# Two-layer modulated network: gated convolution, then three-rate dilated attention, final norm

A Trainium2 kernel in Tile, and a series of changes to it. Each change is traced through the code, then its result is given.

The kernel turns the conditioning vector into modulation columns, some of them during the convolution layer, and runs a gated convolution layer in two halves of the sequence, a dilated attention layer with three rates over eight heads, and a final normalised projection. In `gemm`, float32 matrix products are formed from a high and a low part of each operand, as three matmuls accumulated in PSUM. Attention runs as a software pipeline: `stream(t)` issues score, exchange, value-load, scale, transpose and apply stages at fixed lags, with `LAG + 1` slots for the probability tiles. Intermediate results pass through DRAM tiles such as `x1_d`, `q_d` and `y_d`. Tile derives the semaphores from the tile accesses, and pools opened and released in turn on the left and right sides share SBUF.

## The inputs

The reference program's inputs, by name, type and shape:

~~~text
x: float32 [1, 2048, 1024]
c: float32 [1, 1024]
norm_g: float32 [2, 1024]
w_mod: float32 [2, 1024, 3072]
b_mod: float32 [2, 3072]
conv_w_in: float32 [1, 1024, 4096]
conv_k: float32 [1, 3, 1024]
conv_w_out: float32 [1, 1024, 1024]
dil_w_in: float32 [1, 1024, 8192]
dil_w_out: float32 [1, 1024, 1024]
swa_w_in: float32 [0, 1024, 2560]
swa_sink: float32 [0, 16]
swa_w_out: float32 [0, 1024, 1024]
diff_w_in: float32 [0, 1024, 4096]
diff_lambda: float32 [0, 4, 64]
diff_subln_g: float32 [0, 128]
diff_w_out: float32 [0, 1024, 1024]
final_g: float32 [1024]
~~~

## The kernel

This version passes the check below.

~~~python
import concourse.bass as bass
import concourse.tile as tile
from concourse import mybir
from concourse.masks import make_identity
F32 = mybir.dt.float32
F32R = mybir.dt.float32r
AF = mybir.ActivationFunctionType
ALU = mybir.AluOpType
AX = mybir.AxisListType
PSUM = bass.MemoryType.PSUM
DRAM = bass.MemoryType.DRAM
P = 128
S = 2048
D = 1024
KT = D // P
CH = 512
NCH = S // CH
NH = 8
NG = 3
RATES = (1, 4, 16)
EPS = 1e-6
SCALE = 128.0 ** -0.5
C_C, C_G, C_FG, C_B, C_K, C_END = 0, 8, 24, 32, 80, 104
def build(tc, nc, a):
    V, SC, G, PE, SY = nc.vector, nc.scalar, nc.gpsimd, nc.tensor, nc.sync
    const = tc.alloc_tile_pool(name="const", bufs=1)
    dram = tc.alloc_tile_pool(name="dram", bufs=1, space=DRAM)
    x1_d = [dram.tile([P, KT, CH], F32, name=f"x1_d{c}") for c in range(NCH)]
    q_d = [[dram.tile([P, S], F32, name=f"q_d{h}_{g}") for g in range(NG)] for h in range(NH)]
    k_d = [[dram.tile([P, S], F32, name=f"k_d{h}_{g}") for g in range(NG)] for h in range(NH)]
    z_d = [dram.tile([P, S], F32, name=f"z_d{h}") for h in range(NH)]
    v_d = [dram.tile([S, P], F32, name=f"v_d{h}") for h in range(NH)]
    y_d = [dram.tile([P, S], F32, name=f"y_d{h}") for h in range(NH)]
    st_d = [dram.tile([2, NG, S], F32, name=f"st_d{h}") for h in range(NH)]
    al_d = [dram.tile([NG, S], F32, name=f"al_d{h}") for h in range(NH)]
    sm = const.tile([P, C_END], F32, name="sm")
    SY.dma_start(out=sm, in_=a["small"])
    ident = const.tile([P, P], F32, name="ident")
    make_identity(nc, ident)
    ones = const.tile([P, P], F32, name="ones")
    V.memset(ones, 1.0)
    sc = const.tile([P, KT], F32, name="sc")
    SC.activation(out=sc, in_=sm[:, C_C:C_C + KT], func=AF.Silu)
    mod = const.tile([P, 48], F32, name="mod")
    amul = const.tile([P, 2 * KT], F32, name="amul")
    tl = const.tile([P, KT], F32, name="tl")
    ps_mm = tc.alloc_tile_pool(name="ps_mm", bufs=7, space=PSUM)
    ps_s = tc.alloc_tile_pool(name="ps_s", bufs=1, space=PSUM)
    def mod_cols(pool, layer, j0, bufs, kb, on_pe=False):
        n = 4 * P
        ps = ps_mm.tile([P, CH], F32, name="mm")
        acc = pool.tile([P, n], F32, name="macc", bufs=1)
        row = ps_mm.tile([P, CH], F32, name="mm") if on_pe else None
        for k0 in range(0, KT, kb):
            w = pool.tile([P, kb, n], F32, name="mw", bufs=bufs)
            SY.dma_start(out=w, in_=a["w_mod"][layer, k0 * P:(k0 + kb) * P, j0 * P:j0 * P + n]
                         .rearrange("(k p) n -> p k n", p=P))
            for i in range(kb):
                kt = k0 + i
                if on_pe:
                    PE.matmul(row[0:1, :], sc[:, kt:kt + 1], w[:, i, :], start=kt == 0, stop=kt == KT - 1)
                elif kt == 0:
                    V.tensor_scalar(out=acc, in0=w[:, i, :], scalar1=sc[:, 0:1], scalar2=None, op0=ALU.mult)
                else:
                    V.scalar_tensor_tensor(out=acc, in0=w[:, i, :], scalar=sc[:, kt:kt + 1], in1=acc,
                                           op0=ALU.mult, op1=ALU.add)
        col = layer * 24 + j0
        if on_pe:
            SC.copy(out=acc[0:1, :], in_=row[0:1, :])
            for j in range(4):
                PE.transpose(out=ps[:, j:j + 1], in_=acc[0:1, j * P:(j + 1) * P], identity=ident[0:1, 0:1])
            V.tensor_tensor(out=mod[:, col:col + 4], in0=ps[:, 0:4],
                            in1=sm[:, C_B + col:C_B + col + 4], op=ALU.add)
        else:
            for j in range(4):
                PE.transpose(out=ps[:, j * P:(j + 1) * P], in_=acc[:, j * P:(j + 1) * P], identity=ident)
            V.tensor_reduce(out=mod[:, col:col + 4], in_=ps.rearrange("p (j k) -> p j k", k=P),
                            op=ALU.add, axis=AX.X)
            V.tensor_tensor(out=mod[:, col:col + 4], in0=mod[:, col:col + 4],
                            in1=sm[:, C_B + col:C_B + col + 4], op=ALU.add)
        if 8 <= j0 < 16:
            o = layer * KT + j0 - 8
            V.scalar_tensor_tensor(out=amul[:, o:o + 4], in0=mod[:, col:col + 4], scalar=1.0,
                                   in1=sm[:, C_G + o:C_G + o + 4], op0=ALU.add, op1=ALU.mult)
    def load_w(w, raws, src, j0=0, eng=None):
        n = 1024 // src.shape[-1]
        for k0 in range(0, KT, n):
            raw = raws.tile([P, n, src.shape[-1]], F32, name="wraw", bufs=2)
            sl = slice(k0, k0 + n)
            cl = slice(j0, j0 + src.shape[-1])
            SY.dma_start(out=raw, in_=src[:, sl, :])
            SC.copy(out=w[:, 0, sl, cl], in_=raw)
            (eng or G).tensor_tensor(out=w[:, 1, sl, cl], in0=raw, in1=w[:, 0, sl, cl].bitcast(F32), op=ALU.subtract)
    def load_pair(wpool, s0, s1=None, eng=None):
        w = wpool.tile([P, 2, KT, 2 * P], F32R, name="w", bufs=2)
        load_w(w, wpool, s0)
        if s1 is not None:
            load_w(w, wpool, s1, P, eng)
        return w
    def gemm(ps, lhs, rhs, kts=range(KT), start=True, stop=True):
        n = len(kts)
        for i, kt in enumerate(kts):
            for j, (l, r) in enumerate(((0, 0), (0, 1), (1, 0))):
                PE.matmul(ps, lhs(l, kt), rhs(r, kt), start=start and i == 0 and j == 0,
                          stop=stop and i == n - 1 and j == 2)
    def w_of(w, j=0):
        return lambda l, kt: w[:, l, kt, j * P:(j + 1) * P]
    def h_of(slot, lo=0, n=None):
        hi = lo + (n or slot.shape[-1])
        return lambda r, kt: slot[:, r, kt, lo:hi]
    def split(hi, lo, src):
        SC.copy(out=hi, in_=src)
        V.tensor_tensor(out=lo, in0=src, in1=hi.bitcast(F32), op=ALU.subtract)
    def rstd_pe(pool, xs, n):
        ps = ps_s.tile([P, CH], F32, name="ss")
        for kt, x in enumerate(xs):
            sq = pool.tile([P, CH], F32, name="sq", bufs=2)[:, 0:n]
            SC.activation(out=sq, in_=x, func=AF.Square)
            PE.matmul(ps[:, 0:n], ones, sq, start=kt == 0, stop=kt == KT - 1)
        return rstd_ps(pool, ps, n)
    def rstd_of(pool, acc, n, rpool=None, rname="rstd"):
        ps = ps_s.tile([P, CH], F32, name="ss")
        PE.matmul(ps[:, 0:n], ones, acc[:, 0:n], start=True, stop=True)
        return rstd_ps(pool, ps, n, rpool, rname)
    def rstd_ps(pool, ps, n, rpool=None, rname="rstd"):
        var = pool.tile([P, CH], F32, name="var", bufs=1)[:, 0:n]
        r = (rpool or pool).tile([P, CH], F32, name=rname, bufs=1)[:, 0:n]
        V.tensor_scalar(out=var, in0=ps[:, 0:n], scalar1=1.0 / D, scalar2=EPS, op0=ALU.mult, op1=ALU.add)
        SC.activation(out=r, in_=var, func=AF.Sqrt)
        V.reciprocal(out=r, in_=r)
        V.scalar_tensor_tensor(out=var, in0=var, scalar=-0.5, in1=r, op0=ALU.mult, op1=ALU.mult)
        V.tensor_tensor(out=var, in0=var, in1=r, op=ALU.mult)
        V.scalar_tensor_tensor(out=r, in0=var, scalar=1.5, in1=r, op0=ALU.add, op1=ALU.mult)
        return r
    class SumSq:
        def __init__(self, pool, n, name="acc", bufs=1):
            self.pool, self.n = pool, n
            self.acc = pool.tile([P, CH], F32, name=name, bufs=bufs)[:, 0:n]
            self.first = True
        def add(self, x):
            if self.first:
                SC.activation(out=self.acc, in_=x, func=AF.Square)
                self.first = False
                return
            sq = self.pool.tile([P, CH], F32, name="sq", bufs=1)[:, 0:self.n]
            SC.activation(out=sq, in_=x, func=AF.Square)
            V.tensor_tensor(out=self.acc, in0=self.acc, in1=sq, op=ALU.add)
    def modulate(slot, xs, r, layer):
        for kt in range(KT):
            x = xs(kt) if callable(xs) else xs[kt]
            o = layer * KT + kt
            am = amul[:, o:o + 1]
            sh = mod[:, layer * 24 + kt:layer * 24 + kt + 1]
            hi, lo = slot[:, 0, kt, :], slot[:, 1, kt, :]
            if kt % 2 == 0:
                V.scalar_tensor_tensor(out=x, in0=x, scalar=am, in1=r, op0=ALU.mult, op1=ALU.mult)
                SC.activation(out=hi, in_=x, func=AF.Identity, bias=sh)
                V.scalar_tensor_tensor(out=lo, in0=x, scalar=sh, in1=hi.bitcast(F32), op0=ALU.add, op1=ALU.subtract)
            else:
                G.tensor_tensor(out=x, in0=x, in1=r, op=ALU.mult)
                V.tensor_scalar(out=x, in0=x, scalar1=am, scalar2=sh, op0=ALU.mult, op1=ALU.add)
                SC.copy(out=hi, in_=x)
                G.tensor_tensor(out=lo, in0=x, in1=hi.bitcast(F32), op=ALU.subtract)
    def load_x1(pool, src, bufs):
        x = pool.tile([P, CH], F32, name="xk", bufs=bufs)[:, 0:src.shape[-1]]
        SY.dma_start(out=x, in_=src)
        return x
    def load_xs(pool, src, o, n, bufs):
        return [load_x1(pool, src[:, kt, o:o + n], bufs) for kt in range(KT)]
    def norm(pool, slot, xs, layer):
        n = slot.shape[-1]
        s = SumSq(pool, n)
        for x in xs:
            s.add(x)
        modulate(slot, xs, rstd_of(pool, s.acc, n), layer)
    wp = tc.alloc_tile_pool(name="wp", bufs=2, side="right")
    hp = tc.alloc_tile_pool(name="hA", bufs=1, side="right")
    st = tc.alloc_tile_pool(name="st", bufs=1)
    NA = 342
    hA = []
    xs0 = load_xs(st, a["x"], 0, NA, 16)
    r0 = rstd_pe(st, xs0, NA)
    mod_cols(st, 0, 0, 3, 2)
    mod_cols(st, 0, 8, 3, 2, True)
    wA = [load_pair(wp, a["w0"][0], a["w0"][1])]
    mod_cols(st, 0, 4, 3, 2)
    mod_cols(st, 0, 12, 3, 2, True)
    for i in range(3):
        s = hp.tile([P, 2, KT, NA], F32R, name=f"hA{i}")
        if i == 0:
            modulate(s, xs0, r0, 0)
        else:
            xs0 = load_xs(st, a["x"], i * NA, NA, 16)
            modulate(s, xs0, rstd_pe(st, xs0, NA), 0)
        hA.append(s)
    st.release()
    yp = tc.alloc_tile_pool(name="yp", bufs=2)
    bgs = iter([(0, 16), (0, 20), (1, 0), (1, 4), (1, 8), (1, 12), (1, 16), (1, 20)])
    def in_proj(half, hs, ys):
        lp = tc.alloc_tile_pool(name=f"l0{half}", bufs=2)
        T0 = 0 if half == 0 else S // 2
        n_in = [s.shape[-1] for s in hs]
        tot = sum(n_in)
        for e in range(KT):
            t = lp.tile([P, 1028], F32, name="t")
            if half == 0:
                V.memset(t[:, 0:1], 0.0)
                w = wA.pop() if wA else load_pair(wp, a["w0"][4 * e], a["w0"][4 * e + 1])
            else:
                V.tensor_copy(out=t[:, 0:1], in_=tl[:, e:e + 1])
                V.memset(t[:, tot + 1:tot + 2], 0.0)
                w = load_pair(wp, a["w0"][4 * e], a["w0"][4 * e + 1])
            o = 0
            for s, n in zip(hs, n_in):
                pc = ps_mm.tile([P, CH], F32, name="mm")[:, 0:n]
                gemm(pc, w_of(w, 0), h_of(s))
                px = ps_mm.tile([P, CH], F32, name="mm")[:, 0:n]
                gemm(px, w_of(w, 1), h_of(s))
                cg = lp.tile([P, CH], F32, name="cg")[:, 0:n]
                SC.copy(out=cg, in_=pc)
                V.tensor_tensor(out=t[:, 1 + o:1 + o + n], in0=px, in1=cg, op=ALU.mult)
                o += n
            if half == 0:
                V.tensor_copy(out=tl[:, e:e + 1], in_=t[:, S // 2:S // 2 + 1])
            w = load_pair(wp, a["w0"][4 * e + 2], a["w0"][4 * e + 3])
            o = 0
            for s, n in zip(hs, n_in):
                n = min(n, S // 2 - o)
                pz = ps_mm.tile([P, CH], F32, name="mm")[:, 0:n]
                gemm(pz, w_of(w, 0), h_of(s, 0, n))
                pb = ps_mm.tile([P, CH], F32, name="mm")[:, 0:n]
                gemm(pb, w_of(w, 1), h_of(s, 0, n))
                u = lp.tile([P, CH], F32, name="u")[:, 0:n]
                SC.activation(out=u, in_=pz, func=AF.Silu)
                V.tensor_tensor(out=u, in0=pb, in1=u, op=ALU.mult)
                cv = lp.tile([P, CH], F32, name="cv")[:, 0:n]
                kc = [sm[:, C_K + q * KT + e:C_K + q * KT + e + 1] for q in range(3)]
                SC.activation(out=cv, in_=t[:, o:o + n], func=AF.Copy, scale=kc[0])
                V.scalar_tensor_tensor(out=cv, in0=t[:, o + 1:o + 1 + n], scalar=kc[1], in1=cv,
                                       op0=ALU.mult, op1=ALU.add)
                V.scalar_tensor_tensor(out=cv, in0=t[:, o + 2:o + 2 + n], scalar=kc[2], in1=cv,
                                       op0=ALU.mult, op1=ALU.add)
                V.tensor_tensor(out=cv, in0=cv, in1=u, op=ALU.mult)
                for c in range(2):
                    lo, hi = max(o, c * CH), min(o + n, (c + 1) * CH)
                    if lo < hi:
                        sl = slice(lo - c * CH, hi - c * CH)
                        split(ys[c][:, 0, e, sl], ys[c][:, 1, e, sl], cv[:, lo - o:hi - o])
                o += n
            if e % 2:
                mod_cols(lp, *next(bgs), 2, 1)
        lp.release()
    def y_tile():
        return yp.tile([P, 2, KT, CH], F32R, name="y")
    rp = tc.alloc_tile_pool(name="rp", bufs=1)
    ys = [y_tile(), y_tile()]
    in_proj(0, hA, ys)
    hp.release()
    def wo0(pd):
        return load_pair(wp, a["wo0"][2 * pd], a["wo0"][2 * pd + 1], V)
    hp = tc.alloc_tile_pool(name="hB", bufs=2, side="right")
    op = tc.alloc_tile_pool(name="oA", bufs=1)
    hB = []
    ss = [SumSq(op, CH, f"acc{c}") for c in range(2)]
    for pd in range(KT // 2):
        w = wo0(pd)
        for c in range(2):
            for j in range(2):
                d = 2 * pd + j
                x = op.tile([P, CH], F32, name="xo", bufs=2)
                SY.dma_start(out=x, in_=a["x"][:, d, c * CH:(c + 1) * CH])
                ps = ps_mm.tile([P, CH], F32, name="mm")
                gemm(ps, w_of(w, j), h_of(ys[c]))
                V.scalar_tensor_tensor(out=x, in0=ps, scalar=mod[:, 16 + d:17 + d], in1=x,
                                       op0=ALU.mult, op1=ALU.add)
                SY.dma_start(out=x1_d[c][:, d, :], in_=x)
                ss[c].add(x)
        if pd < 2:
            s = hp.tile([P, 2, KT, CH], F32R, name="hB")
            norm(op, s, load_xs(op, a["x"], (pd + 2) * CH, CH, 9), 0)
            hB.append(s)
    r01 = [rstd_of(op, ss[c].acc, CH, rp, f"r{c}") for c in range(2)]
    op.release()
    ys = [y_tile(), y_tile()]
    in_proj(1, hB, ys)
    hp.release()
    hp = tc.alloc_tile_pool(name="hC", bufs=2, side="right")
    op = tc.alloc_tile_pool(name="oB", bufs=1)
    h1 = {}
    XB = 12
    w = None
    for c in (2, 3):
        xs = load_xs(op, a["x"], c * CH, CH, XB)
        ss = SumSq(op, CH, bufs=2)
        pds = range(KT // 2) if c == 2 else range(KT // 2 - 1, -1, -1)
        keep = {} if c == 2 else keep
        for i, pd in enumerate(pds):
            w = keep.pop(pd) if pd in keep else wo0(pd)
            if c == 2 and pd >= KT // 2 - 2:
                keep[pd] = w
            for j in range(2):
                d = 2 * pd + j
                ps = ps_mm.tile([P, CH], F32, name="mm")
                gemm(ps, w_of(w, j), h_of(ys[c - 2]))
                V.scalar_tensor_tensor(out=xs[d], in0=ps, scalar=mod[:, 16 + d:17 + d], in1=xs[d],
                                       op0=ALU.mult, op1=ALU.add)
                SY.dma_start(out=x1_d[c][:, d, :], in_=xs[d])
                ss.add(xs[d])
            if c == 2 and i in (0, 2):
                cc = i // 2
                h1[cc] = hp.tile([P, 2, KT, CH], F32R, name="hC")
                modulate(h1[cc], lambda kt: load_x1(op, x1_d[cc][:, kt, :], XB), r01[cc], 1)
        r = rstd_of(op, ss.acc, CH)
        h1[c] = y_tile()
        modulate(h1[c], xs, r, 1)
    def z_part(w, pr, cs):
        for c in cs:
            for j in range(2):
                ps = ps_mm.tile([P, CH], F32, name="mm")
                gemm(ps, w_of(w, j), h_of(h1[c]))
                zs = op.tile([P, CH], F32, name="xk", bufs=XB)
                SC.activation(out=zs, in_=ps, func=AF.Silu)
                SY.dma_start(out=z_d[2 * pr + j][:, c * CH:(c + 1) * CH], in_=zs)
    wz = [load_pair(wp, a["wz"][0], a["wz"][1]), load_pair(wp, a["wz"][2], a["wz"][3])]
    z_part(wz[0], 0, (0, 1, 2))
    z_part(wz[1], 1, (0, 1, 2))
    z_part(wz[0], 0, (3,))
    z_part(wz[1], 1, (3,))
    for pr in (2, 3):
        z_part(load_pair(wp, a["wz"][2 * pr], a["wz"][2 * pr + 1]), pr, range(NCH))
    op.release()
    rp.release()
    l1 = tc.alloc_tile_pool(name="l1", bufs=1)
    cos = l1.tile([P, S], F32, name="cos")
    sin = l1.tile([P, S], F32, name="sin")
    SY.dma_start(out=cos, in_=a["cos"])
    SY.dma_start(out=sin, in_=a["sin"])
    l1v = tc.alloc_tile_pool(name="l1v", bufs=1)
    for p in range(NCH):
        w = load_pair(wp, a["wv"][p])
        for c in range(NCH):
            vt = l1v.tile([P, 4, 2 * P], F32, name="vt", bufs=2)
            for tb in range(0, 4, 2):
                ps = ps_mm.tile([P, CH], F32, name="mm")
                for j in range(2):
                    gemm(ps[:, j * 2 * P:(j + 1) * 2 * P], h_of(h1[c], (tb + j) * P, P),
                         lambda l, kt: w[:, l, kt, :])
                SC.copy(out=vt[:, tb:tb + 2, :].rearrange("p t n -> p (t n)"), in_=ps)
            for j in range(2):
                SY.dma_start(out=v_d[2 * p + j][c * CH:(c + 1) * CH, :].rearrange("(t q) e -> q t e", q=P),
                             in_=vt[:, :, j * P:(j + 1) * P])
    l1v.release()
    l1r = tc.alloc_tile_pool(name="l1r", bufs=2)
    for hd in range(NH):
        for g in range(NG):
            r = RATES[g]
            n = CH // r
            u = (hd * NG + g) * 2
            w = load_pair(wp, a["wqk"][u], a["wqk"][u + 1])
            Rs = [l1r.tile([P, S], F32, name=f"R{j}", bufs=1) for j in range(2)]
            for c in (3, 2, 0, 1):
                cs = slice(c * CH, (c + 1) * CH)
                for j in range(2):
                    ps = ps_mm.tile([P, CH], F32, name="mm")
                    gemm(ps, w_of(w, j), h_of(h1[c]))
                    sw = l1r.tile([P, CH], F32, name="sw", bufs=1)
                    SC.copy(out=sw[0:64], in_=ps[64:128])
                    SC.copy(out=sw[64:128], in_=ps[0:64])
                    m1 = l1r.tile([P, CH], F32, name="m1", bufs=1)
                    V.tensor_tensor(out=m1, in0=ps, in1=cos[:, cs], op=ALU.mult)
                    G.tensor_tensor(out=sw, in0=sw, in1=sin[:, cs], op=ALU.mult)
                    V.tensor_tensor(out=Rs[j].rearrange("p (r j) -> p j r", r=r)[:, c * n:(c + 1) * n, :],
                                    in0=m1.rearrange("p (j r) -> p j r", r=r),
                                    in1=sw.rearrange("p (j r) -> p j r", r=r), op=ALU.add)
            SY.dma_start(out=q_d[hd][g], in_=Rs[0])
            SY.dma_start(out=k_d[hd][g], in_=Rs[1])
    l1r.release()
    l1.release()
    yp.release()
    hp.release()
    wp.release()
    ps_s.release()
    ps_mm.release()
    LAG = 37
    UN = 24
    mk = tc.alloc_tile_pool(name="mk", bufs=1)
    sl2 = tc.alloc_tile_pool(name="sl2", bufs=1, side="right")
    qkp = tc.alloc_tile_pool(name="qkp", bufs=2)
    at = tc.alloc_tile_pool(name="at", bufs=2, side="right")
    ps_t = tc.alloc_tile_pool(name="ps_t", bufs=3, space=PSUM)
    ps_o = tc.alloc_tile_pool(name="ps_o", bufs=2, space=PSUM)
    ps_q = tc.alloc_tile_pool(name="ps_q", bufs=3, space=PSUM, side="right")
    mask = mk.tile([P, 7 * P], F32, name="mask")
    SY.dma_start(out=mask, in_=a["mask"])
    NB = (16, 4, 1)
    stats, qk, prs, als, vts, zts, Os, po_now, aqs, pts = {}, {}, {}, {}, {}, {}, {}, {}, {}, {}
    def block(g, b):
        res, i = divmod(b, NB[g])
        base = res * (S // RATES[g])
        if g == 2:
            return base, [(base, b)], 6 * P
        last = S // RATES[g] - P
        vi = i if g == 0 else 4 * i + res
        step = 1 if g == 0 else 4
        chunks = [(base + max(0, i * P - 64), vi), (base + min(last, i * P + 64), vi + step)]
        return base + i * P, chunks, (2 if i == 0 else 4 if i == NB[g] - 1 else 0) * P
    def load_qk(hd, g, u):
        if u == 0:
            qk[hd, g] = [qkp.tile([P, S], F32, name=n) for n in ("q", "k")]
            SY.dma_start(out=qk[hd, g][0], in_=q_d[hd][g])
            SY.dma_start(out=qk[hd, g][1], in_=k_d[hd][g])
    def pass1(hd, g, u):
        if u == 0 and g == 0:
            stats[hd] = at.tile([P, NG, 2, 16], F32, name="stat")
        q, k = qk[hd, g]
        stat = stats[hd]
        pq = ps_q.tile([P, 2, 2 * P], F32, name="pq")
        pr = at.tile([P, 2, 2 * P], F32, name="pr", bufs=LAG + 1)
        prs[hd, g, u] = pr
        for j in range(2):
            b = 2 * u + j
            q0, chunks, mcol = block(g, b)
            n = len(chunks) * P
            if n == P or chunks[1][0] - chunks[0][0] == P:
                PE.matmul(pq[:, j, 0:n], q[:, q0:q0 + P], k[:, chunks[0][0]:chunks[0][0] + n], start=True, stop=True)
            else:
                for ci, (kk, _) in enumerate(chunks):
                    PE.matmul(pq[:, j, ci * P:(ci + 1) * P], q[:, q0:q0 + P], k[:, kk:kk + P], start=True, stop=True)
            V.tensor_tensor_reduce(out=pr[:, j, 0:n], in0=pq[:, j, 0:n], in1=mask[:, mcol:mcol + n],
                                   scale=-SCALE, scalar=3.0e38, op0=ALU.add, op1=ALU.min,
                                   accum_out=stat[:, g, 0, b:b + 1])
            SC.activation(out=pr[:, j, 0:n], in_=pr[:, j, 0:n], func=AF.Exp, scale=-1.0,
                          bias=stat[:, g, 0, b:b + 1], accum_out=stat[:, g, 1, b:b + 1])
    def exchange_a(hd):
        stat = stats.pop(hd)
        pst = ps_t.tile([P, 2, 2, P], F32, name="pt").rearrange("p a b q -> p (a b q)")
        PE.transpose(out=pst[0:96, 0:P], in_=stat.rearrange("p g s b -> p (g s b)"), identity=ident)
        sT = at.tile([96, P], F32, name="aQ", bufs=1)
        SC.copy(out=sT[0:32].rearrange("p (r a) -> p r a", r=16),
                in_=pst[0:32, 0:P].rearrange("p (a r) -> p r a", r=16))
        SC.copy(out=sT[32:64].rearrange("p (b a) -> p b a", b=4),
                in_=pst[32:64, 0:P].rearrange("p (a b) -> p b a", b=4))
        SC.copy(out=sT[64:96], in_=pst[64:96, 0:P])
        for s_ in range(2):
            SY.dma_start(out=st_d[hd][s_, 0].rearrange("(r i a) -> i r a", r=16, a=8),
                         in_=sT[16 * s_:16 * s_ + 16].rearrange("p (r a) -> p r a", r=16))
            for res in range(4):
                p0 = 32 + 16 * s_ + 4 * res
                SY.dma_start(out=st_d[hd][s_, 1].rearrange("(b r i a) -> r i b a", b=4, r=4, a=32)[res],
                             in_=sT[p0:p0 + 4].rearrange("p (b a) -> p b a", b=4))
            SY.dma_start(out=st_d[hd][s_, 2].rearrange("(r a) -> r a", a=P), in_=sT[64 + 16 * s_:64 + 16 * s_ + 16])
    def exchange_b(hd):
        al = at.tile([P, 2, NG, 16], F32, name="al", bufs=1)
        SY.dma_start(out=al, in_=st_d[hd].rearrange("s g (q t) -> q s g t", t=16))
        nm = at.tile([P, 16], F32, name="nm", bufs=1)
        V.tensor_tensor(out=nm, in0=al[:, 0, 0, :], in1=al[:, 0, 1, :], op=ALU.min)
        V.tensor_tensor(out=nm, in0=nm, in1=al[:, 0, 2, :], op=ALU.min)
        ex = at.tile([P, NG, 16], F32, name="ex", bufs=1)
        for g in range(NG):
            V.tensor_tensor(out=ex[:, g, :], in0=nm, in1=al[:, 0, g, :], op=ALU.subtract)
        SC.activation(out=ex, in_=ex, func=AF.Exp)
        V.tensor_tensor(out=al[:, 1], in0=al[:, 1], in1=ex, op=ALU.mult)
        V.tensor_tensor(out=nm, in0=al[:, 1, 0, :], in1=al[:, 1, 1, :], op=ALU.add)
        V.tensor_tensor(out=nm, in0=nm, in1=al[:, 1, 2, :], op=ALU.add)
        V.reciprocal(out=nm, in_=nm)
        for g in range(NG):
            V.tensor_tensor(out=ex[:, g, :], in0=ex[:, g, :], in1=nm, op=ALU.mult)
        SY.dma_start(out=al_d[hd].rearrange("g (q t) -> q g t", t=16), in_=ex)
    def exchange_c(hd):
        aT = at.tile([16, NG, P], F32, name="aT", bufs=1)
        SY.dma_start(out=aT[:, 0, :].rearrange("p (r a) -> p r a", r=16),
                     in_=al_d[hd][0].rearrange("(r i a) -> i r a", r=16, a=8))
        for res in range(4):
            SY.dma_start(out=aT[4 * res:4 * res + 4, 1, :].rearrange("p (b a) -> p b a", b=4),
                         in_=al_d[hd][1].rearrange("(b r i a) -> r i b a", b=4, r=4, a=32)[res])
        SY.dma_start(out=aT[:, 2, :], in_=al_d[hd][2].rearrange("(r a) -> r a", a=P))
        aQ = at.tile([16, 2, P], F32, name="aQ", bufs=1)
        V.tensor_copy(out=aQ[:, 0, :].rearrange("p (a r) -> p r a", r=16),
                      in_=aT[:, 0, :].rearrange("p (r a) -> p r a", r=16))
        V.tensor_copy(out=aQ[:, 1, :].rearrange("p (a b) -> p b a", b=4),
                      in_=aT[:, 1, :].rearrange("p (b a) -> p b a", b=4))
        aqs[hd] = (aQ, aT)
    def exchange_d(hd):
        aQ, aT = aqs.pop(hd)
        pa = ps_t.tile([P, 2, 2, P], F32, name="pt").rearrange("p a b q -> p (a b q)")
        for g in range(NG):
            PE.transpose(out=pa[:, 16 * g:16 * g + 16], in_=aQ[:, g, :] if g < 2 else aT[:, 2, :],
                         identity=ident[0:16, 0:16])
        als[hd] = at.tile([P, NG * 16], F32, name="alq")
        V.tensor_copy(out=als[hd], in_=pa[:, 0:48])
    def load_v(hd, g, u):
        if u:
            return
        vt = at.tile([P, 20, P], F32, name="v")
        vd = v_d[hd]
        if g == 0:
            SY.dma_start(out=vt[:, 0, :], in_=vd[0:P, :])
            SY.dma_start(out=vt[:, 1:16, :], in_=vd[64:S - 64, :].rearrange("(j q) e -> q j e", q=P))
            SY.dma_start(out=vt[:, 16, :], in_=vd[S - P:S, :])
        elif g == 1:
            va = vt.rearrange("p (j c) e -> p j (c e)", c=4)
            SY.dma_start(out=va[:, 0, :], in_=vd[0:4 * P, :].rearrange("(q c) e -> q (c e)", c=4))
            SY.dma_start(out=va[:, 1:4, :], in_=vd[256:S - 256, :].rearrange("(j q c) e -> q j (c e)", q=P, c=4))
            SY.dma_start(out=va[:, 4, :], in_=vd[S - 4 * P:S, :].rearrange("(q c) e -> q (c e)", c=4))
        else:
            SY.dma_start(out=vt[:, 0:16, :], in_=vd.rearrange("(q c) e -> q c e", c=16))
        vts[hd, g] = vt
    def scale(hd, g, u):
        pr, al = prs[hd, g, u], als[hd]
        n = P if g == 2 else 2 * P
        for j in range(2):
            b = 2 * u + j
            eng = G if j == 0 and u % 2 == 0 else V
            eng.tensor_scalar(out=pr[:, j, 0:n], in0=pr[:, j, 0:n], scalar1=al[:, 16 * g + b:16 * g + b + 1],
                              scalar2=None, op0=ALU.mult)
    def flip(hd, g, u):
        pr = prs.pop((hd, g, u))
        pt = ps_t.tile([P, 2, 2, P], F32, name="pt")
        nc_ = 1 if g == 2 else 2
        for j in range(2):
            for ci in range(nc_):
                PE.transpose(out=pt[:, j, ci, :], in_=pr[:, j, ci * P:(ci + 1) * P], identity=ident)
        ptS = at.tile([P, 2, 2, P], F32, name="ptS", bufs=3)
        if u % 3 == 0:
            V.tensor_copy(out=ptS[:, :, 0:nc_, :], in_=pt[:, :, 0:nc_, :])
        else:
            SC.copy(out=ptS[:, :, 0:nc_, :], in_=pt[:, :, 0:nc_, :])
        pts[hd, g, u] = ptS
    def apply(hd, g, u):
        if u == 0 and g == 0:
            Os[hd] = at.tile([P, S], F32, name="O")
        if u == 0 and g == 2:
            zts[hd] = at.tile([P, S], F32, name="zt", bufs=1)
            SY.dma_start(out=zts[hd], in_=z_d[hd])
        vt, ptS = vts[hd, g], pts.pop((hd, g, u))
        if u % 2 == 0:
            po_now[0] = ps_o.tile([P, 4, P], F32, name="po")
        po = po_now[0]
        for j in range(2):
            b = 2 * u + j
            _, chunks, _ = block(g, b)
            for ci, (_, vc) in enumerate(chunks):
                PE.matmul(po[:, b % 4, :], vt[:, vc, :], ptS[:, j, ci, :], start=ci == 0, stop=ci == len(chunks) - 1)
        if u % 2 == 0:
            return
        b4 = 2 * (u - 1)
        O = Os[hd]
        src = po.rearrange("p b q -> p (b q)")
        if g == 0:
            SC.copy(out=O[:, b4 * P:(b4 + 4) * P], in_=src)
        else:
            n = 4 // NB[g]
            dst = O.rearrange("p (j r) -> p r j", r=RATES[g])[:, b4 // NB[g]:b4 // NB[g] + n, :]
            V.tensor_tensor(out=dst, in0=src.rearrange("p (r j) -> p r j", r=n), in1=dst, op=ALU.add)
    def finish(hd):
        O, zt = Os.pop(hd), zts.pop(hd)
        for c in range(NCH) if hd == NH - 1 else ():
            cs = slice(c * CH, (c + 1) * CH)
            V.tensor_tensor(out=O[:, cs], in0=O[:, cs], in1=zt[:, cs], op=ALU.mult)
            if c == 0:
                split(y0[:, 0, hd, :], y0[:, 1, hd, :], O[:, cs])
        if hd < NH - 1:
            V.tensor_tensor(out=O[:, 0:CH], in0=O[:, 0:CH], in1=zt[:, 0:CH], op=ALU.mult)
            split(y0[:, 0, hd, :], y0[:, 1, hd, :], O[:, 0:CH])
            G.tensor_tensor(out=O[:, CH:], in0=O[:, CH:], in1=zt[:, CH:], op=ALU.mult)
        G.dma_start(out=y_d[hd], in_=O)
    order = [(hd, g, u) for hd in range(NH) for g in range(NG) for u in range(8)]
    def stream(t):
        units = ((load_qk, -4), (pass1, 0), (load_v, LAG - 8), (scale, LAG - 3), (flip, LAG), (apply, LAG + 1))
        heads = ((exchange_a, 0), (exchange_b, 4), (exchange_c, 8), (exchange_d, 11), (finish, LAG + 3))
        for what, lag in units[:2]:
            if 0 <= t - lag < len(order):
                what(*order[t - lag])
        for what, lag in heads:
            k = t - (UN - 1) - lag
            if k >= 0 and k % UN == 0 and k // UN < NH:
                what(k // UN)
        for what, lag in units[2:]:
            if 0 <= t - lag < len(order):
                what(*order[t - lag])
    y0 = sl2.tile([P, 2, KT, CH], F32R, name="y0")
    for t in range(-4, len(order)):
        stream(t)
    qkp.release()
    ps_q.release()
    wp = tc.alloc_tile_pool(name="wp2", bufs=4)
    ps_m = tc.alloc_tile_pool(name="ps_m", bufs=3, space=PSUM, side="right")
    def wo1(pool, d, bufs):
        w = pool.tile([P, 2, KT, P], F32R, name="wo", bufs=bufs)
        load_w(w, wp, a["wo1"][d], 0, V if d % 2 or d > 3 else G)
        return w
    def load_y(slot, pool, c, kts=range(KT)):
        for kt in kts:
            yt = pool.tile([P, CH], F32, name="xk", bufs=12)
            SY.dma_start(out=yt, in_=y_d[kt][:, c * CH:(c + 1) * CH])
            split(slot[:, 0, kt, :], slot[:, 1, kt, :], yt)
    wos = [wo1(wp, d, 4) for d in range(4)]
    early = []
    for t in range(len(order), len(order) + LAG + 4):
        stream(t)
        d, m = divmod(t - len(order), 4)
        if m == 3 and d < 3:
            ps = ps_m.tile([P, CH], F32, name="mo")
            gemm(ps, w_of(wos[d]), h_of(y0), range(KT - 2), stop=False)
            early.append(ps)
    for kt in (KT - 2, KT - 1):
        for d in range(3):
            gemm(early[d], w_of(wos[d]), h_of(y0), [kt], start=False, stop=kt == KT - 1)
    at.release()
    ps_o.release()
    ps_t.release()
    ps_m2 = tc.alloc_tile_pool(name="ps_m2", bufs=4, space=PSUM)
    ps_s = tc.alloc_tile_pool(name="ps_s2", bufs=1, space=PSUM)
    wp3 = tc.alloc_tile_pool(name="wp3", bufs=4, side="right")
    o1 = tc.alloc_tile_pool(name="o1", bufs=2, side="right")
    for d in range(4, KT):
        wos.append(wo1(wp3, d, 4))
    def out_chunk(c, lo, n, y, pre=()):
        xs = load_xs(o1, x1_d[c], lo, n, 12)
        ss = SumSq(o1, n, bufs=2)
        for d in range(KT):
            if d < len(pre):
                ps = pre[d]
            else:
                ps = ps_m2.tile([P, CH], F32, name="mo2")[:, 0:n]
                gemm(ps, w_of(wos[d]), h_of(y, lo, n))
            V.scalar_tensor_tensor(out=xs[d], in0=ps, scalar=mod[:, 40 + d:41 + d], in1=xs[d],
                                   op0=ALU.mult, op1=ALU.add)
            ss.add(xs[d])
        r = rstd_of(o1, ss.acc, n)
        for d in range(KT):
            V.scalar_tensor_tensor(out=xs[d], in0=xs[d], scalar=sm[:, C_FG + d:C_FG + d + 1],
                                   in1=r, op0=ALU.mult, op1=ALU.mult)
            SY.dma_start(out=a["out"][:, d, c * CH + lo:c * CH + lo + n], in_=xs[d])
    out_chunk(0, 0, CH, y0, early)
    for c in range(1, NCH):
        y = o1.tile([P, 2, KT, CH], F32R, name="y1", bufs=2)
        load_y(y, o1, c)
        for lo, n in ([(0, CH)] if c < NCH - 1 else [(0, CH // 2), (CH // 2, CH // 2)]):
            out_chunk(c, lo, n, y)
    for p_ in (o1, wp3, ps_s, ps_m2, ps_m, wp, sl2, mk, dram, const):
        p_.release()
def kernel(x, c, norm_g, w_mod, b_mod, conv_w_in, conv_k, conv_w_out, dil_w_in, dil_w_out,
           swa_w_in, swa_sink, swa_w_out, diff_w_in, diff_lambda, diff_subln_g, diff_w_out, final_g):
    import numpy as np
    import concourse.bacc as bacc
    from concourse.bass_utils import run_bass_kernel_spmd
    con = np.ascontiguousarray
    x, c, norm_g, w_mod, b_mod = (np.asarray(t) for t in (x, c, norm_g, w_mod, b_mod))
    conv_w_in, conv_k, conv_w_out = (np.asarray(t) for t in (conv_w_in, conv_k, conv_w_out))
    dil_w_in, dil_w_out, final_g = (np.asarray(t) for t in (dil_w_in, dil_w_out, final_g))
    def tiles(w, n=P):
        return con(w.reshape(KT, P, -1, n).transpose(2, 1, 0, 3))
    arrays = {}
    arrays["x"] = con(x[0].reshape(S, KT, P).transpose(2, 1, 0))
    cols = np.concatenate([c.reshape(-1, P), norm_g.reshape(-1, P), final_g.reshape(-1, P),
                           b_mod.reshape(-1, P), conv_k.reshape(-1, P)], axis=0)
    arrays["small"] = con(cols.T)
    arrays["w_mod"] = con(w_mod)
    wi = tiles(conv_w_in[0]).reshape(4, KT, P, KT, P)
    arrays["w0"] = con(wi[[1, 2, 3, 0]].transpose(1, 0, 2, 3, 4)).reshape(4 * KT, P, KT, P)
    arrays["wo0"] = tiles(conv_w_out[0])
    wd = tiles(dil_w_in[0])
    wq = wd[0:24].reshape(NG, NH, P, KT, P)
    wk = wd[24:48].reshape(NG, NH, P, KT, P)
    arrays["wqk"] = con(np.stack([wq, wk], axis=2).transpose(1, 0, 2, 3, 4, 5)).reshape(48, P, KT, P)
    arrays["wv"] = tiles(con(dil_w_in[0][:, 6144:7168]), 2 * P)
    arrays["wz"] = con(wd[56:64])
    arrays["wo1"] = tiles(dil_w_out[0])
    inv = (10000.0 ** (-np.arange(0, P, 2, dtype=np.float64) / P)).astype(np.float32)
    ang = np.arange(S, dtype=np.float32)[:, None] * inv[None, :]
    cs, sn = np.cos(ang).T, np.sin(ang).T
    arrays["cos"] = con(np.concatenate([cs, cs], axis=0))
    arrays["sin"] = con(np.concatenate([-sn, sn], axis=0))
    qi = np.arange(P)[:, None]
    ki = np.arange(P)[None, :]
    band = lambda off: np.where(np.abs(ki + off - qi) <= 64, 0.0, -1e30).astype(np.float32)
    left, right, mid = band(-64), band(64), band(0)
    first = np.where(ki < 64, mid, np.float32(-1e30))
    last = np.where(ki >= 64, mid, np.float32(-1e30))
    arrays["mask"] = con(np.concatenate([left, right, first, right, left, last, mid], axis=1))
    nc = bacc.Bacc("TRN2", target_bir_lowering=False, num_devices=1)
    aps = {}
    for n, v in arrays.items():
        aps[n] = nc.dram_tensor(f"in_{n}", v.shape, F32, kind="ExternalInput").ap()
    aps["out"] = nc.dram_tensor("out", (P, KT, S), F32, kind="ExternalOutput").ap()
    with tile.TileContext(nc) as tc:
        build(tc, nc, aps)
    r = run_bass_kernel_spmd(nc, [{f"in_{n}": v for n, v in arrays.items()}], core_ids=[0])
    out = np.asarray(r.results[0]["out"]).reshape(P, KT, S)
    return con(out.transpose(2, 1, 0)).reshape(1, S, D)
~~~

## The check

Each version is built for the chip and then run in the instruction-level simulator with its race detector on. The run must end, and the outputs must be finite and agree with the reference within bounds. A version can fail by a data race (a PSUM bank conflict among them), a semaphore race, a deadlock, NaN or inf, wrong values, a read of memory that it has not written, or a refusal by the build. The simulator fills memory that was never written with NaN and refuses most reads of bytes that still belong to an earlier tile. Tile gives a tile its slot at its first write; tiles of one tag take their slots in the order in which the code first writes them, while other ready work may be reordered; a deadlock over slots is found when the kernel is built.

## Change 1, to the kernel above

~~~diff
--- before.py
+++ after.py
@@ -291,7 +291,7 @@
     w = None
     for c in (2, 3):
         xs = load_xs(op, a["x"], c * CH, CH, XB)
-        ss = SumSq(op, CH, bufs=2)
+        ss = SumSq(op, CH)
         pds = range(KT // 2) if c == 2 else range(KT // 2 - 1, -1, -1)
         keep = {} if c == 2 else keep
         for i, pd in enumerate(pds):
~~~

In the loop over `c in (2, 3)`, the change gives `SumSq` one `acc` slot in `oB` in place of two. Two things are to be checked: whether the last read of the first chunk's `acc`, in `rstd_of`, precedes the second chunk's first write to `acc` in code order, and whether everything the first chunk needs to release `acc` can finish without waiting on the second chunk's tiles.

The iteration with `c == 2` reaches, after its `pds` loop, `r = rstd_of(op, ss.acc, CH)`, whose `PE.matmul(ps[:, 0:n], ones, acc[:, 0:n], start=True, stop=True)` is the last read of that sum. The iteration with `c == 3` walks `pds` downwards, so its first write to `acc` is the `AF.Square` of `xs[6]`, later in code order. The two `modulate` calls inside the `pds` loop take `r01[cc]`, already computed into `rp`, and the one after the loop takes `r`. One accumulator is live at a time, and the later Square waits for the slot the matmul frees.

That matmul needs eight adds over `xs[0]` to `xs[7]`. These tiles fill eight of the `XB = 12` slots of `xk`, and the two `modulate` passes stream `x1_d` through the other four. The chunk's `xk`, `mm` and `sq` tiles precede the next chunk's in their tags. Its four weight pairs pass through two `w` slots; `keep` retains pairs 2 and 3 only, after pairs 0 and 1 are consumed. The tile `h1[c] = y_tile()` is written after the matmul. The first chunk therefore finishes without any tile of the second.

Verdict: it passes the check.

Result: the version passed the check.

## Change 2, on top of change 1

~~~diff
--- before.py
+++ after.py
@@ -133,9 +133,9 @@
         V.scalar_tensor_tensor(out=r, in0=var, scalar=1.5, in1=r, op0=ALU.add, op1=ALU.mult)
         return r
     class SumSq:
-        def __init__(self, pool, n, name="acc", bufs=1):
+        def __init__(self, pool, n):
             self.pool, self.n = pool, n
-            self.acc = pool.tile([P, CH], F32, name=name, bufs=bufs)[:, 0:n]
+            self.acc = pool.tile([P, CH], F32, name="acc", bufs=2)[:, 0:n]
             self.first = True
         def add(self, x):
             if self.first:
@@ -261,7 +261,7 @@
     hp = tc.alloc_tile_pool(name="hB", bufs=2, side="right")
     op = tc.alloc_tile_pool(name="oA", bufs=1)
     hB = []
-    ss = [SumSq(op, CH, f"acc{c}") for c in range(2)]
+    ss = [SumSq(op, CH) for c in range(2)]
     for pd in range(KT // 2):
         w = wo0(pd)
         for c in range(2):
@@ -617,7 +617,7 @@
         wos.append(wo1(wp3, d, 4))
     def out_chunk(c, lo, n, y, pre=()):
         xs = load_xs(o1, x1_d[c], lo, n, 12)
-        ss = SumSq(o1, n, bufs=2)
+        ss = SumSq(o1, n)
         for d in range(KT):
             if d < len(pre):
                 ps = pre[d]
~~~

The change drops `SumSq`'s name and buffer arguments, so every accumulator is tagged `acc` with two slots in its pool. Two things are to be checked: whether the `acc` tiles live together in `oA`, counting the one `norm` makes, never outnumber the slots, and whether the `acc` tiles of successive chunks in `oB` and `o1` are each read by `rstd_of` before their slot is rewritten.

In `oA`, `ss = [SumSq(op, CH) for c in range(2)]` makes two accumulators. Each gets its first `AF.Square` in pass `pd == 0` and its last read in `rstd_of(op, ss[c].acc, CH, rp, f"r{c}")`, after the `pd` loop. Inside pass 0, `norm` makes a third through `s = SumSq(pool, n)`. Three live tiles meet two slots, so `norm`'s first Square waits for a read after the loop.

That read needs eight adds per chunk, and pass 0 supplies two. Tag `sq` has one slot. `norm`'s second `s.add(x)` is next to take it, and `V.tensor_tensor(out=self.acc, in0=self.acc, in1=sq, op=ALU.add)`, which would free it, needs the accumulator that is still unwritten. The add of `d = 2` into `ss[0]` needs a later `sq` tile. So `ss[0]` stays at two adds, `rstd_of` cannot read it, its slot is not freed, and `norm` cannot begin: the circle is closed.

In `oB` and `o1`, `rstd_of` reads each sum before the following chunk's first write, so two slots suffice there.

Verdict: it deadlocks.

Result: the version deadlocked.

~~~text
DeadlockException: Deadlock detected!
Tile xk_3912 (needed by I-3913, InstDMACopy from kernel.py::166) is waiting for a slot of tag 'xk' (without tag= or offset=, a tile's tag is its name) of pool 'oA' (bufs=9); all of that tag's slots are held by xk_3695, xk_3697, xk_3699, xk_3701, xk_3703, xk_3705, xk_3707, xk_3709, xk_3910.
Tile acc_3711 (needed by I-3712, InstActivation from kernel.py::142) is waiting for a slot of tag 'acc' (without tag= or offset=, a tile's tag is its name) of pool 'oA' (bufs=2); all of that tag's slots are held by acc_3559, acc_3560.
Tile sq_3716 (needed by I-3717, InstActivation from kernel.py::146) is waiting for a slot of tag 'sq' (without tag= or offset=, a tile's tag is its name) of pool 'oA' (bufs=1); all of that tag's slots are held by sq_3713.
[cut]
~~~

## Change 3, to the kernel above

~~~diff
--- before.py
+++ after.py
@@ -261,7 +261,7 @@
     hp = tc.alloc_tile_pool(name="hB", bufs=2, side="right")
     op = tc.alloc_tile_pool(name="oA", bufs=1)
     hB = []
-    ss = [SumSq(op, CH, f"acc{c}") for c in range(2)]
+    ss = [SumSq(op, CH) for c in range(2)]
     for pd in range(KT // 2):
         w = wo0(pd)
         for c in range(2):
~~~

The change gives the two `SumSq` accumulators kept across the `pd` loop in `oA` the default tag `acc` with one slot, in place of `acc0` and `acc1`. Two things are to be checked: whether each accumulator's last read comes before the other's first write to the slot, and whether the `acc` tile that `norm` makes in the same pool can obtain a slot when it is first written.

Pass `pd == 0` calls `ss[c].add(x)` for `c = 0`, then for `c = 1`. The first call's `AF.Square` takes the only `acc` slot for `ss[0]`; the last read of that tile is `rstd_of(op, ss[c].acc, CH, rp, f"r{c}")`, after all four passes. The first Square of `ss[1]`, at `d = 0`, therefore waits for a read after the loop.

That read needs eight adds into `ss[0]`, and pass 0 gives two. Tag `sq` also has one slot. The add of `d = 1` into `ss[1]` is next to take it, and its `V.tensor_tensor(out=self.acc, in0=self.acc, in1=sq, op=ALU.add)` needs the accumulator not yet written, so the slot is not freed. The add of `d = 2` into `ss[0]` needs a later `sq` tile. `ss[0]` stays at two adds of eight, keeps the `acc` slot, and `ss[1]` never starts: a deadlock.

The `acc` of `norm` is a second fault, since it too would need a slot inside the loop. It stands third in the tag, behind `ss[1]`, so `ss[1]` blocks first.

Verdict: it deadlocks.

Result: the version deadlocked.

~~~text
DeadlockException: Deadlock detected!
Tile xk_3912 (needed by I-3913, InstDMACopy from kernel.py::166) is waiting for a slot of tag 'xk' (without tag= or offset=, a tile's tag is its name) of pool 'oA' (bufs=9); all of that tag's slots are held by xk_3695, xk_3697, xk_3699, xk_3701, xk_3703, xk_3705, xk_3707, xk_3709, xk_3910.
Tile acc_3560 (needed by I-3661, InstActivation from kernel.py::142) is waiting for a slot of tag 'acc' (without tag= or offset=, a tile's tag is its name) of pool 'oA' (bufs=1); all of that tag's slots are held by acc_3559.
Tile sq_3713 (needed by I-3714, InstActivation from kernel.py::146) is waiting for a slot of tag 'sq' (without tag= or offset=, a tile's tag is its name) of pool 'oA' (bufs=1); all of that tag's slots are held by sq_3691.
[cut]
~~~

## Change 4, to the kernel above

~~~diff
--- before.py
+++ after.py
@@ -390,7 +390,7 @@
     ps_t = tc.alloc_tile_pool(name="ps_t", bufs=3, space=PSUM)
     ps_o = tc.alloc_tile_pool(name="ps_o", bufs=2, space=PSUM)
     ps_q = tc.alloc_tile_pool(name="ps_q", bufs=3, space=PSUM, side="right")
-    mask = mk.tile([P, 7 * P], F32, name="mask")
+    mask = at.tile([P, 7 * P], F32, name="mask", bufs=1)
     SY.dma_start(out=mask, in_=a["mask"])
     NB = (16, 4, 1)
     stats, qk, prs, als, vts, zts, Os, po_now, aqs, pts = {}, {}, {}, {}, {}, {}, {}, {}, {}, {}
@@ -415,7 +415,7 @@
         q, k = qk[hd, g]
         stat = stats[hd]
         pq = ps_q.tile([P, 2, 2 * P], F32, name="pq")
-        pr = at.tile([P, 2, 2 * P], F32, name="pr", bufs=LAG + 1)
+        pr = at.tile([P, 2, 2 * P], F32, name="pr", bufs=LAG + 2)
         prs[hd, g, u] = pr
         for j in range(2):
             b = 2 * u + j
@@ -435,7 +435,7 @@
         stat = stats.pop(hd)
         pst = ps_t.tile([P, 2, 2, P], F32, name="pt").rearrange("p a b q -> p (a b q)")
         PE.transpose(out=pst[0:96, 0:P], in_=stat.rearrange("p g s b -> p (g s b)"), identity=ident)
-        sT = at.tile([96, P], F32, name="aQ", bufs=1)
+        sT = at.tile([96, P], F32, name="sT", bufs=1)
         SC.copy(out=sT[0:32].rearrange("p (r a) -> p r a", r=16),
                 in_=pst[0:32, 0:P].rearrange("p (a r) -> p r a", r=16))
         SC.copy(out=sT[32:64].rearrange("p (b a) -> p b a", b=4),
~~~

The change moves `mask` from `mk` to `at`, adds one `pr` slot, and gives `sT` its own tag. Two things are to be checked: whether the enlarged `at` fits in SBUF beside every pool open with it, `qkp` and later `wp2` included, and whether `mask` in its single `at` slot stays intact from its load until the last `pass1` reads it.

`wp2` holds four `wo` tiles of 2 × 8 × 128 × 4 = 8,192 bytes and two `wraw` tiles of 4,096, which is 40,960 bytes per partition. It opens after `qkp.release()` but before `at.release()`, beside `const`, `sl2` and `at`.

In `at`, `pr` now takes 39 × 2,048 = 79,872 bytes, `v` 20,480, `O` 16,384, `zt` 8,192, `ptS` 6,144 and `mask` 3,584. The small tags `stat`, `aQ`, `sT`, `al`, `nm`, `ex`, `aT` and `alq` take 4,864, for 139,520 in all. `y0` adds 32,768 and `const` 1,760: 174,048. The Trainium skill's page on SBUF gives 224 KiB less 16 KiB of descriptor scratch, or 212,992 bytes. With `qkp`'s 32,768 the sum is 206,816 and fits. For `wp2` no more than 38,944 bytes remain, at least 2,016 too few, so the pool cannot be placed.

`mask` has a tag of its own, is loaded by one DMA, and is read by `pass1` through `t = 191`, before `at.release()`. Its contents would stay intact; the capacity alone stops the build.

Verdict: the build refuses it.

Result: the version was refused by the build.

~~~text
ValueError: Not enough space for pool "wp2" with 40 kb per partition, max_allocated=0 in MemoryType.SB. There was 37.875 kb per partition left
  Pool allocated at kernel.py:586
  line 688, in kernel: build(tc, nc, aps)
  line 642, in build: p_.release()
~~~
